# A change to a kernel

A Trainium2 kernel in Tile. Each change is traced through the code before it is run; then its result is given, and at the end why.

## The inputs

From the reference program:

~~~python
D_MODEL = 1024
BATCH = 1
SEQ = 256
DEPTH = 2
HEAD_DIM = 64
DIL_PAIRS = ((128, 1), (512, 4), (2048, 16))
N_DIL_GROUPS = len(DIL_PAIRS)
DIL_HEADS_PER_GROUP = 4
DIL_HEADS = N_DIL_GROUPS * DIL_HEADS_PER_GROUP
SB_HEADS = 4
DIL_WIDTH = DIL_HEADS * HEAD_DIM
SB_WIDTH = SB_HEADS * HEAD_DIM
DIL_OUT_WIDTH = DIL_HEADS_PER_GROUP * HEAD_DIM
N_BRANCHES = 2
IN_COLS = 3 * DIL_WIDTH + 3 * SB_WIDTH + N_BRANCHES * D_MODEL
D_FF = 2816
CONV_WIDTH = 3
ROPE_THETA = 500000.0
ROPE_DIM = HEAD_DIM // 4
Q_BLOCK = 128
NORM_EPS = 1e-5
MAX_POS_OFFSET = 4096
MASK_VALUE = -1e30
CHUNK = 64
N_MEM = 256
EPS = 1e-6
NEG_INF = -1e30
H_A = 8
DH_A = 64
D_LAT = 128
H_IDX = 8
DH_IDX = 64
TOPK_MAX = 256
H_B = 4
DH_B = 64
H_C = 16
H_C_KV = 2
G_C = H_C // H_C_KV
DH_C = 64
WINDOW = 128
WIN_CHUNKS = WINDOW // CHUNK
BAND = (WIN_CHUNKS + 1) * CHUNK
H_X = 4
DH_X = 64
D_FF_2 = 4 * D_MODEL
N_BUCKETS = 32
MAX_DIST = 1024
H_BIAS = H_A + H_B + H_C
N_EVEN = (DEPTH + 1) // 2
N_ODD = DEPTH // 2
def setup_inputs(seed=0):
    out = dict(first_inputs(seed))
    for name, value in second_inputs(seed + 1).items():
        if name != "x":
            out[name + "_2"] = value
    return out
def setup_inputs(seed=0):
    import zlib
    import numpy as np
    out = dict(_drawn_inputs(seed))
    spreads = {}
    factors = {'od_sinks_2': 8.0}
    for name, (base, spread) in spreads.items():
        noise = np.random.default_rng([zlib.crc32(name.encode()), seed]).standard_normal(out[name].shape)
        drawn = base * np.exp(spread * noise) if base else spread * noise
        out[name] = __import__('jax').numpy.asarray(drawn.astype(out[name].dtype))
    for name, factor in factors.items():
        out[name] = (out[name] * factor).astype(out[name].dtype)
    return out
~~~

## The kernel

This version passes the check below. Parts that the changes do not touch are left out, as marked.

~~~python
import math
from contextlib import ExitStack
import numpy as np
import concourse.bass as bass
import concourse.tile as tile
from concourse import mybir
from concourse._compat import with_exitstack
F32 = mybir.dt.float32
F32R = mybir.dt.float32r
I32 = mybir.dt.int32
AF = mybir.ActivationFunctionType
OP = mybir.AluOpType
# ... lines 13 to 15 left out
P = 128
T = 256
D = 1024
KC = D // P
DEPTH = 2
D_FF = 2816
FC = D_FF // P
# ... lines 23 to 30 left out
WB = 8
TCARGS = dict(schedule_with_timeline_sim=True)
SET_EXP = "natural_log_exp_and_others"
V_MIX, V_FFN, V_BG, V_CW, V_CB = 0, 8, 16, 32, 98
# ... lines 35 to 41 left out
EV_Q, EV_C, EV_QI, EV_KI, EV_WI, EV_QB, EV_KB, EV_VB = 0, 512, 640, 1152, 1216, 1224, 1736, 2248
def plan():
    out = []
    def units(name, c0, n, k=KC, C=256, step=4):
        for c in range(c0, c0 + n * C, C):
            for k0 in range(0, k, step):
                out.append((name, k0, min(step, k - k0), c, C))
    def two(name, ca, cb):
        for k0 in range(0, KC, 4):
# ... lines 51 to 64 stand in the diff
            units(f"w_pb{l}", 512 * j, 1, k=2, C=512)
        tail(f"w_out{l}", KC)
        for j in range(11):
            units(f"w_up{l}", 256 * j, 1)
            units(f"w_up{l}", D_FF + 256 * j, 1)
        tail(f"w_down{l}", FC)
    for l in range(DEPTH):
        if l == 0:
            units("xa_wkv0", 0, 1, C=128, step=8)
# ... lines 74 to 94 left out
        units(f"xa_wo{l}", 0, 2, k=2, C=512)
        two(f"w1{l}", 0, 256)
        units(f"w1{l}", 512, 14)
        tail(f"w2{l}", 32)
        if l == 0:
            units("xa_wkv1", 0, 1, C=128, step=8)
    return out
def starts(blocks):
    out = [0]
    for _, _, nk, _, C in blocks:
# ... lines 105 to 111 stand in the diff
    nc = tc.nc
    act, dve, pe, pool = nc.scalar, nc.vector, nc.tensor, nc.gpsimd
    cp = ctx.enter_context(tc.tile_pool(name="const", bufs=1))
    wp = ctx.enter_context(tc.tile_pool(name="wts", bufs=1))
    ap = ctx.enter_context(tc.tile_pool(name="acts", bufs=1))
    pp = ctx.enter_context(tc.tile_pool(name="psum", bufs=1, space=PSUM))
    dp = ctx.enter_context(tc.tile_pool(name="dram", bufs=1, space=DRAM))
    def f(x):
# ... lines 120 to 125 stand in the diff
    def no_sync(later, earlier):
        tc.add_manual_dep(later, earlier.name, mybir.DependencyInfo(
            mybir.DependencyClass.NoSync, mybir.DependencyReason.DATA), reason="table order")
    def table_set(name):
        pre = act.preload_act_table_set(name).ins
        for i in phase["ins"]:
            no_sync(pre, i)
        phase["pre"], phase["ins"] = pre, []
    def actf(*args, **kw):
        i = act.activation(*args, **kw).ins
        no_sync(i, phase["pre"])
        phase["ins"].append(i)
    table_set("trig_and_small")
    W = plan()
    start = starts(W)
    state = {"n": 0, "next": 0, "limit": len(W), "after": None, "sum": None}
    ready = {}
    def prep(i, pieces=1):
        name, k0, nk, c0, C = W[i]
        raw = wp.tile([P, nk, C], F32, tag="raw", name=f"raw{i}", bufs=3)
        src = A["wt"][start[i]:start[i] + P * nk * C].rearrange("(p k c) -> p k c", p=P, k=nk)
# ... lines 147 to 162 stand in the diff
        state["n"] += 1
        ahead()
        return ready.pop(i)
    def ahead():
        while state["next"] < max(state["n"], min(state["limit"], state["n"] + LEAD)):
            prep(state["next"])
            state["next"] += 1
    def hold(on):
        i = state["n"]
        if not on:
            state["limit"] = len(W)
            if i:
                ahead()
            return
# ... lines 177 to 210 stand in the diff
        return slice(c * P, c * P + P)
    def proj_t(name, c0, x, k=KC, tag="mm"):
        ps = bank(tag, "mm")
        for k0 in range(0, k, 4):
            nk = min(4, k - k0)
            w = take(name, c0, k0)
            for kk, c in order(nk):
                mm3(ps[:, c], cut(w[kk], col(c)), x(k0 + kk), start=(k0 + kk == 0 and c == 0),
                    stop=(k0 + kk == k - 1))
        return ps
    def proj_t2(name, ca, cb, x):
        ps = [bank("pT", "mm"), bank("pT", "mm")]
# ... lines 223 to 236 stand in the diff
        for k0 in range(0, k, 8):
            w = take(name, c0, k0)
# ... lines 239 to 263 stand in the diff
    pos = cp.tile([P, 2], I32, name="pos")
    nc.gpsimd.dma_start(pos, A["positions"].rearrange("o (i p) -> p (o i)", p=P))
    nc.scalar.dma_start(vec, A["vecs"])
    nc.sync.dma_start(x[0], xt[:, 0:2])
    prep(0, 2)
    state["next"] = 1
# ... lines 270 to 287 left out
    m_sb = sb("bias", "m_sb")
# ... lines 289 to 292 left out
    def rsqrt(o, ps, which, n=D):
        actf(o, ps, AF.Ln, bias=eps[:, which:which + 1], scale=1.0 / n)
        actf(o, o, AF.Exp, scale=-0.5)
    class Sums:
# ... lines 297 to 300 left out
        def part(self, s, last=False):
            first = self.ps is None
            if first:
                self.ps = bank("ms", "ssum", (T,))
            state["sum"] = pe.matmul(self.ps, ones, s, start=first, stop=last).ins
        def pair(self, src):
            sq = sb("sq", "sq")
            act.activation(sq, src, AF.Square)
            if self.i >= self.n:
                self.part(sq[:, 0])
                self.part(sq[:, 1])
            elif self.acc is None:
                self.acc = sq
            else:
                pool.tensor_tensor(self.acc, self.acc, sq, op=OP.add)
            self.i += 1
            if self.i == self.n:
                fo = sb("row", "fold", (T,))
                pool.tensor_tensor(fo, self.acc[:, 0], self.acc[:, 1], op=OP.add)
                if self.n < 3:
                    self.part(fo)
                else:
                    self.parts.append(fo)
        def chunk(self, src):
            sq = sb("row", "sqc", (T,))
            act.activation(sq, src, AF.Square)
            self.i += 1
            if self.n < 3:
                self.part(sq, last=(self.i == 5))
            elif self.i == 4:
                dve.tensor_tensor(self.parts[0], self.parts[0], sq, op=OP.add)
            else:
                self.parts.append(sq)
        def rows(self, which, o=None):
            r = sb("row", "rstd", (T,)) if o is None else o
# ... lines 336 to 347 left out
            r = sb("sm", "rcol", (2, 2)) if o is None else o
# ... lines 349 to 354 left out
    def bias_load(o, h):
        src = bass.AP(tensor=skew.tensor, offset=skew.offset + h * P * 385 + 127, ap=[[384, P], [1, T]])
        nc.gpsimd.dma_start(o, src)
    def bias_tile(heads, mask=None):
        t = sb("bias", "bias", (len(heads), T))
# ... lines 360 to 366 left out
    def split_half(ps, hi, lo):
        act.activation(hi, ps, AF.Copy)
        dve.tensor_tensor(lo, ps, f(hi), op=OP.subtract)
# ... lines 370 to 374 left out
        s0 = sb("ft", "pT0s")
# ... lines 376 to 381 left out
        s1 = sb("ft", "pT1s", (2, n1))
        act.activation(s1, t1, AF.Copy)
        return s0, s1
    def pv_pair(s0, s1, v, n1):
        o = bank("pv", "pv", (T,))
        for h in range(2):
            oo = o[h * 64:h * 64 + 64]
# ... lines 389 to 391 left out
    def exps(p, mx, cols, scale=1.0, src=None, sinks=None):
        n = len(cols)
        nm = sb("sm", "nm", (n,))
# ... lines 395 to 397 left out
        den = sb("sm", "den", (n,))
        src = p if src is None else src
# ... lines 400 to 403 left out
        rd = sb("sm", "rd", (den.shape[1],))
# ... lines 405 to 409 left out
        live = []
# ... lines 411 to 426 left out
    COLS = [slice(384 * h + TILE[i].start, 384 * h + TILE[i].stop) for h in range(2) for i in range(2)]
# ... lines 428 to 445 left out
    def first_sums():
        ns = Sums()
# ... lines 448 to 459 left out
    posf = sb("sm", "posf", (2,))
    dve.tensor_copy(posf, pos)
    ang = sb("sm", "ang", (2, 8))
    for i in range(2):
        dve.tensor_scalar(ang[:, i], invf, posf[:, i:i + 1], None, op0=OP.mult)
    turns = sb("sm", "turns", (2, 8))
# ... lines 466 to 473 left out
    hang = sb("sm", "hang", (2, 8))
    actf(hang, ang, AF.Sin, scale=0.5)
# ... lines 476 to 481 left out
    def relative_bias():
        onehot = sb("p", "onehot", (512,))
        nc.gpsimd.dma_start(onehot[0:32], A["onehot"])
        ps = bank("ms", "brel", (512,), part=28)
# ... lines 486 to 491 left out
        def copy(h0, n=4):
            src = bass.AP(tensor=bdram.tensor, offset=bdram.offset + h0 * 384, ap=[[384, n], [0, P], [1, 384]])
            dst = bass.AP(tensor=skew.tensor, offset=skew.offset + h0 * P * 385,
                          ap=[[P * 385, n], [385, P], [1, 384]])
            return nc.gpsimd.dma_start(dst, src).ins
        return skew, copy
# ... lines 498 to 507 stand in the diff
                rt = nat[:, i].rearrange("p (h d) -> p h d", h=4)[:, :, 0:16]
                rt = rt.rearrange("p h (b r) -> p h b r", b=2)
                dve.tensor_tensor(ra[:, i], rt, trig[:, 0, i][:, None].to_broadcast([P, 4, 2, 8]), op=OP.mult)
                for b in range(2):
                    dve.tensor_tensor(rb[:, i, :, b], rt[:, :, 1 - b],
                                      trig[:, 1, i, b][:, None].to_broadcast([P, 4, 8]), op=OP.mult)
                dve.tensor_tensor(rt, ra[:, i], rb[:, i], op=OP.add)
            pt = bank("pT", "qT")
# ... lines 516 to 551 stand in the diff
                n = (i + 1) * P
                banks = [[0, 1, 2]] if i == 0 else [[0, 1], [2]]
                p = sb(("ft", "p")[i], "pd", (3 * n,))
                pv = p.rearrange("p (g n) -> p g n", g=3)
                mx = sb("sm", "mx", (2,))
                for b, gs in enumerate(banks):
                    s = bank("sc", "sd", (len(gs), n))
                    for g in gs:
                        pe.matmul(s[:, g - gs[0]], head(qT[g], hh)[:, col(i)], head(kT[g], hh)[:, :n],
                                  start=(g == gs[0]), stop=True, skip_group_check=True)
# ... lines 562 to 570 left out
            t1 = sb("ft", "pd1", (3, P))
# ... lines 572 to 577 left out
            oo = o[(hh % 2) * 64:(hh % 2) * 64 + 64]
# ... lines 579 to 581 left out
            for g in range(3):
                pe.matmul(oo[:, P:], vn[g][:, 1, vs], t1[:, g], start=False, stop=(g == 2),
                          skip_group_check=True)
            put(ya, hh, o)
        def sb_head(hh):
# ... lines 587 to 597 left out
            for c0, c1 in ((0, T), (T, 384)):
                dve.tensor_tensor(a[:, c0:c1], a[:, c0:c1], m_sb[:, 0, :c1 - c0], op=OP.mult)
            pe.matmul(z[:, 0:T], m_tri[:, 0], a[:, 0:T], start=False, stop=False, skip_group_check=True)
            pe.matmul(z[:, P:T], m_tri[:, 1], a[:, T:], start=False, stop=False, skip_group_check=True)
            pe.matmul(z[:, T:], m_tri[:, 0], a[:, T:], start=False, stop=True, skip_group_check=True)
            for c0, c1 in ((0, T), (T, 384)):
                dve.tensor_tensor(b[:, c0:c1], z[:, c0:c1], m_sb[:, 1, :c1 - c0], op=OP.add)
            actf(b, b, AF.Exp, scale=0.125)
            o = bank("pv", "pvs", (T,))
            oo = o[(hh % 2) * 64:(hh % 2) * 64 + 64]
            vs = slice(hh * 64, hh * 64 + 64)
# ... lines 609 to 619 stand in the diff
                (dil_slot, sb_head, dil_slot, sb_head, sb_head, sb_head)[j]((2, 0, 3, 1, 2, 3)[j])
            gates.append(rows_unit(3072 + 256 * j, "gate"))
        table_set("sigmoid_and_others")
        for j in (0, 4, 1, 5, 2, 6, 3, 7):
            for c in range(2):
                actf(gates[j][:, c], gates[j][:, c], AF.Sigmoid, bias=vcol(vb + V_BG + 2 * j + c))
        mixed = Split("hs")
        for j in range(4):
            if j % 2 == 0:
                pa, pb = take(f"w_pa{l}", 256 * j), take(f"w_pb{l}", 256 * j)
            m = []
            for w, y, g, tag in ((pa, ya, gates[j], "mm"), (pb, yb, gates[4 + j], "pT")):
# ... lines 632 to 638 stand in the diff
            pool.tensor_tensor(m[0], m[0], m[1], op=OP.add)
            mixed.add(m[0])
        def residual(w, y, k, gains):
# ... lines 642 to 664 stand in the diff
        table_set(SET_EXP)
        hh = Split("hs")
        for j in range(11):
            o = proj_t(f"w_up{l}", 256 * j, h)
            if j == 0:
                rr = nrm.rows(0)
# ... lines 671 to 673 left out
            a = sb("ft", "fa")
            dve.tensor_tensor(a, o, over(rr), op=OP.mult)
            t = sb("ft", "ftt")
# ... lines 677 to 686 left out
            if l == 0 and 2 <= j < 9:
                pace = pool.tensor_copy(sb("sm", "pace", (1,)), a[:, 0, 0:1]).ins
                no_sync(copy(4 * (j - 2)), pace)
            hh.add(a)
        last = l == DEPTH - 1
        if last:
            mem = []
# ... lines 694 to 700 stand in the diff
                    mn.pair(t)
                else:
                    mn.chunk(t[:, 0])
                    mn.chunk(t[:, 1])
        x, h, nrm = residual(f"w_down{l}", hh, FC, None if last else (lambda c: vcol(V_L1 + V_MIX + c)))
# ... lines 706 to 708 left out
    r1 = nrm.rows(0)
# ... lines 710 to 712 left out
    def mem_operand(l, mem):
        hm = Split("hs")
# ... lines 715 to 722 left out
    def mem_values(l, hm):
        o = proj_n(f"xa_wkv{l}", 256, hm)
        vn = sb("mv", "mv")
# ... lines 726 to 728 left out
    hm = mem_operand(0, mem)
    lprod = sb("sm", "lp", (64,))
    lsum = sb("sm", "ls", (2,))
# ... lines 732 to 744 left out
    def in_order(made):
        for p, q in zip(made, made[1:]):
            no_sync(q, p)
    def operand(make, gains, n=3):
        hn = Split("xs")
        ns = Sums(n)
        steps = {}
        made = []
        for c in range(8):
# ... lines 754 to 760 stand in the diff
                return dve.scalar_tensor_tensor(lo, t, g, f(hi), op0=OP.mult, op1=OP.subtract)
            if c == 0:
                steps.setdefault(c + len(fs), []).append(lambda: hold(False))
            for n, fn in enumerate(fs):
                steps.setdefault(c + n, []).append(fn)
            steps[c + len(fs) - 1].append(split_hi)
            steps.setdefault(c + len(fs), []).append(split_lo)
            def sums(c=c, t=t):
# ... lines 769 to 781 left out
    xn = []
    def final_norm(c):
        if c % 2 == 0:
            xn.append(sb("x", f"x{c // 2}"))
        t, old = xn[c // 2][:, c % 2], x[c // 2][:, c % 2]
        return [lambda: dve.scalar_tensor_tensor(t, old, vcol(V_FIN + c), r1, op0=OP.mult, op1=OP.mult)], t
    mk = sb("mk", "mk")
    state["sum"] = sum1
    mem_keys(0, hm, mk, 0)
# ... lines 791 to 797 stand in the diff
        o0, o1 = proj_t2("ev_in", 1800, 2056, h)
        rr = nrm.rows(1)
        rc = nrm.cols(1)
        r8 = sb("row", "r8", (T,))
# ... lines 802 to 816 stand in the diff
            sq = sb("row", "csq", (T,))
            act.activation(sq, kc[:, 1], AF.Square)
            ps = bank("ms", "cs", (T,))
            pe.matmul(ps, ones, sq, start=True, stop=True)
            rk = sb("row", "rk", (T,))
            rsqrt(rk, ps, 1, n=128)
            dve.scalar_tensor_tensor(kc[:, 1], kc[:, 1], vcol(V_KV), rk, op0=OP.mult, op1=OP.mult)
            split_half(kc[:, 1], lat[:, 0], lat[:, 1])
# ... lines 825 to 836 left out
        def index_scores(hp):
            s = score_banks(lambda m: half(qi[hp // 2], hp % 2, m), lambda m: half(kc, 0, m))
            for hh in range(2):
                hd = 2 * hp + hh
                r = sb("ft", "relu", (384,))
                act.activation(r, s[hh], AF.Relu)
                for i in range(2):
                    n = (i + 1) * P
                    prev = m_chunk[:, T - n:] if hd == 0 else work[i]
# ... lines 846 to 864 stand in the diff
            for it in range(first, last):
                for i in range(2):
                    dve.max(out=m8[i], in_=work[i])
# ... lines 868 to 871 left out
        def diff_pair(hp):
            pl, dens = [], []
# ... lines 874 to 878 left out
                mx = sb("sm", "mx", (4,))
# ... lines 880 to 886 left out
            for hh in range(2):
                p, rd = pl[hh], inverse(dens[hh])
                dve.tensor_scalar(rd[:, 2:4], rd[:, 2:4], nlam, None, op0=OP.mult)
                for i in range(2):
                    c0, c1 = COLS[i], COLS[2 + i]
                    dve.tensor_scalar(p[:, c1], p[:, c1], rd[:, 2 + i:3 + i], None, op0=OP.mult)
                    dve.scalar_tensor_tensor(p[:, c0], p[:, c0], rd[:, i:i + 1], p[:, c1], op0=OP.mult, op1=OP.add)
            s0, s1 = lay_p(lambda hh, i, kt: pcol(pl[hh])(0, i, kt), P)
            yield
            o = bank("pv", "pvb")
            for hh in range(2):
                vs = col(hh)
                pe.matmul(o[:, hh], vb[hp][:, 0, vs], s0[:, hh], start=(hh == 0), stop=False, skip_group_check=True)
# ... lines 900 to 906 stand in the diff
            for hh in range(2):
                pe.matmul(ps[:, hh], ones, sq[:, hh], start=(hh == 0), stop=True, skip_group_check=True)
# ... lines 909 to 915 stand in the diff
            s = score_banks(lambda m: half(q, hp % 2, m), lambda m: half(ka[hp // 2], hp % 2, m))
            p = sb("p", "pa", (768,))
            mx = sb("sm", "mx", (4,))
            bs = sb("p", "bs", (768,))
            for n, c in enumerate(COLS):
                m, i = n // 2, n % 2
                state["pool"] = pool.tensor_tensor(bs[:, c], bt[:, m, T - (i + 1) * P:], work[i], op=OP.add).ins
            for n, c in enumerate(COLS):
                dve.tensor_tensor_reduce(p[:, c], s[n // 2][:, TILE[n % 2]], bs[:, c], 1.0, -3e38, op0=OP.add,
                                         op1=OP.max, accum_out=mx[:, n:n + 1])
            den = exps(p, mx, COLS)
            yield
            normalise(p, inverse(den), COLS)
# ... lines 929 to 936 stand in the diff
                  lambda: index_scores(2), lambda: index_scores(3),
                  diff_pair(1), lambda: choose(0, 8), latent_kv, "step", lambda: dsa_operands(1288), "step",
                  lambda: dsa_operands(1544), "step", *[dsa_pair(hp) for hp in range(4)]])
        return "ev_out", o_all
    def odd(h, nrm):
        o0, o1 = proj_t2("od_in", 1024, 0, h)
        rr = nrm.rows(1)
        r8 = sb("row", "r8", (T,))
        dve.tensor_scalar(r8, rr, 0.125, None, op0=OP.mult)
        kv = scaled(o0, rr, "kv")
        qs = [scaled(o1, r8, "qo")]
# ... lines 948 to 954 stand in the diff
            qs.append(scaled(proj_t("od_in", 256 * j, h), r8, "qo"))
        W_ = 386
        at = [0, 129, W_, W_ + 129]
        full = [slice(a, a + n) for a, n in zip(at, (129, 257, 129, 257))]
        cols = [slice(a, a + n) for a, n in zip(at, (128, 256, 128, 256))]
        def pair(ch):
            j, c = ch // 2, ch % 2
            bt = bias_tile([12 + ch, 20 + ch], m_band)
            p = sb("p", "po", (2 * W_,))
            pool.tensor_copy(p.rearrange("p (h c) -> p h c", h=2)[:, :, 128::257],
                             sink4[:, ch].rearrange("p (h i) -> p h i", h=2))
            s = score_banks(lambda m: half(qs[j], c, m), lambda m: half(kv, 0, m))
            mx = sb("sm", "mx", (4,))
            for n, cc in enumerate(cols):
                m, i = n // 2, n % 2
                dve.tensor_tensor_reduce(p[:, cc], s[m][:, TILE[i]], bt[:, m, T - (i + 1) * P:], 1.0, -3e38,
                                         op0=OP.add, op1=OP.max, accum_out=mx[:, n:n + 1])
            den = exps(p, mx, full, sinks=sink4[:, ch])
            yield
            normalise(p, inverse(den), cols)
            s0, s1 = lay_p(lambda hd, i, kt: p[:, at[2 * hd + i] + 128 * kt:at[2 * hd + i] + 128 * kt + 128], P)
# ... lines 976 to 984 stand in the diff
                seq.append(lambda j=j: more(j + 1))
            seq += [pair(2 * j), pair(2 * j + 1)]
        pipeline(seq)
        return "od_out", o_all
    def cross(h, nrm, l, mv, hm):
# ... lines 990 to 996 stand in the diff
            for m in range(2):
                s = bank(("sc", "mm")[c], "sx", (512,))
                for i in range(2):
                    pe.matmul(s[:, XC[i]], half(q, c, m)[:, col(i)], half(mk, c, m), start=(i == 0),
                              stop=True, skip_group_check=True)
                ss.append(s)
            yield
# ... lines 1004 to 1010 stand in the diff
                normalise(p, inverse(den), XC)
            yield
# ... lines 1013 to 1025 stand in the diff
            self.dve = eng == "dve"
        def scale(self, o, i, c):
            if self.dve:
                dve.tensor_scalar(o, i, self.gains(c), None, op0=OP.mult)
            else:
                act.activation(o, i, AF.Copy, scale=self.gains(c))
        def pair(self, j, ps):
            self.sums.pair(ps)
            y = sb("ft", "y")
            for c in range(2):
                self.scale(y[:, c], ps[:, c], 2 * j + c)
            self.ys.append(y)
        def chunk(self, c, ps):
            if c == 6:
# ... lines 1040 to 1045 stand in the diff
            if c % 2 == 0:
                xn.append(sb("x", f"x{c // 2}"))
            t = xn[c // 2][:, c % 2]
            yc = y.ys[c // 2][:, c % 2]
            if c in POOLED:
                pool.tensor_tensor(yc, yc, r, op=OP.mult)
            return ([] if c in POOLED else [lambda: dve.tensor_tensor(yc, yc, r, op=OP.mult)]) + [
                    lambda: dve.tensor_tensor(t, old[c // 2][:, c % 2], yc, op=OP.add)], t
        return make
    for l in range(DEPTH):
        name, oo = even(h, nrm) if l == 0 else odd(h, nrm)
# ... lines 1057 to 1069 stand in the diff
                t = sb("p", f"mem{j}")
                nc.sync.dma_start(t, mt[:, 2 * j:2 * j + 2])
                mem.append(t)
        y = Output(lambda c: gain2(l, 3, c), 0, "dve")
        hold(True)
        w = [take(f"xa_wo{l}", 0), take(f"xa_wo{l}", 512)]
        banks = [bank(t, "mm") for t in ("mm", "mm", "sc", "sc")]
# ... lines 1077 to 1083 stand in the diff
                if k and c >= 6:
                    y.chunk(c, outs[c])
        xn = []
        h, nrm = operand(close(y, y.sums.rows(1)), lambda c: gain2(l, 4, c))
        x = xn
        hh = Split("hs")
        for j in range(16):
            if j == 0:
                os = proj_t2(f"w1{l}", 0, 256, h)
            o = os[j] if j < 2 else proj_t(f"w1{l}", 256 * j, h)
            if j == 0:
                rr = nrm.rows(1)
            t = sb("ft", "mr_")
            dve.scalar_tensor_tensor(t, o, 0.0, over(rr), op0=OP.max, op1=OP.mult)
# ... lines 1098 to 1104 stand in the diff
            r = y.sums.rows(1)
            mk = sb("mk", "mk")
            mem_keys(1, hm, mk, 0)
            h, nrm = operand(close(y, r), lambda c: gain2(l + 1, 0, c))
            x = xn
        else:
            ot = out.rearrange("(k p) t -> p k t", p=P)
            r = y.sums.rows(1)
            for j, eng in ((3, pool), (0, dve), (1, dve), (2, dve)):
                t = y.ys[j]
                eng.tensor_tensor(t, t, over(r), op=OP.mult)
                eng.tensor_tensor(t, t, x[j], op=OP.add)
                nc.sync.dma_start(ot[:, 2 * j:2 * j + 2], t)
    assert state["n"] == len(W)
def host_layout(inp):
    n = {k: np.asarray(v) for k, v in inp.items()}
    c = np.ascontiguousarray
    A = {"xT": c(n["x"][0].T), "memT": c(n["mem_2"][0].T), "positions": c(n["positions"])}
    for l in range(DEPTH):
        for a, b in (("w_in", "w_in"), ("w_pa", "w_proj_a"), ("w_pb", "w_proj_b"), ("w_out", "w_out"), ("w_up", "w_up"),
# ... lines 1125 to 1130 stand in the diff
    vb = ev[:, EV_VB:]
    qb, kb = ev[:, EV_QB:EV_KB], ev[:, EV_KB:EV_VB]
    A["ev_in"] = c(np.concatenate([ki, ki, ev[:, EV_C:EV_QI], vb[:, :256], wi[:, :4], vb[:, 256:], wi[:, 4:],
                                   ev[:, EV_QI:EV_KI], ev[:, EV_Q:EV_C], qb[:, :256], kb[:, :256], qb[:, 256:],
                                   kb[:, 256:]], axis=1))
    A["ev_uk"] = c(n["ev_a_w_uk_2"][0].reshape(512, 128).T)
    A["ev_uv"] = c(n["ev_a_w_uv_2"][0].transpose(1, 0, 2).reshape(128, 512))
    A["ev_out"] = c(np.roll(n["ev_w_out_2"][0], 512, axis=0))
# ... lines 1139 to 1142 left out
    W = plan()
    start = starts(W)
    A["wt"] = np.empty(start[-1], np.float32)
    for i, (name, k0, nk, c0, C) in enumerate(W):
# ... lines 1147 to 1164 left out
def shape_constants():
    f4 = np.float32
    C = {"ident": np.eye(P, dtype=f4)}
    C["invf"] = np.tile((500000.0 ** (-np.arange(0, 16, 2) / 16.0)).astype(f4), (P, 1))
# ... lines 1169 to 1189 left out
def kernel(**inputs):
# ... lines 1191 to 1195 left out
    arrays, A = {}, {}
    for name, a in host_layout(inputs).items():
        arrays[f"in_{name}_dram"] = a
        A[name] = nc.dram_tensor(f"in_{name}_dram", a.shape, _mybir.dt.from_np(a.dtype), kind="ExternalInput").ap()
# ... lines 1200 to 1204 left out
~~~

## The check

Each version is built for the chip and then run in the instruction-level simulator with its race detector on. The run must end, and the outputs must be finite and agree with the reference within bounds. A version can fail by a data race, a semaphore race, a deadlock, NaN or inf, wrong values, a read of memory that it has not written, or a refusal by the build. The simulator fills memory that was never written with NaN and refuses most reads of bytes that still belong to an earlier tile. Tile gives a tile its slot at its first write; tiles of one tag take their slots in the order in which the code first writes them, while other ready work may be reordered; a deadlock over slots is found when the kernel is built.

## Change 1, to the kernel above

~~~diff
--- before.py
+++ after.py
@@ -51,14 +51,11 @@
             for c in (ca, cb):
                 out.append((name, k0, 4, c, 256))
     def tail(name, k):
-        units(name, 0, 3, k=k)
-        units(name, 768, 2, k=k, C=128, step=8)
+        units(name, 0, 8, k=k, C=128, step=8)
     for l in range(DEPTH):
         w = f"w_in{l}"
-        units(w, 768, 3)
-        units(w, 0, 3)
-        units(w, 1536, 3)
-        units(w, 2304, 3)
+        units(w, 0, 5, C=512, step=2)
+        units(w, 2560, 2)
         units(w, 3072, 8)
         for j in range(2):
             units(f"w_pa{l}", 512 * j, 1, k=2, C=512)
@@ -105,7 +102,7 @@
         out.append(out[-1] + P * nk * C)
     return out
 POOLED = (3, 5, 7)
-BUFS = {"x": 5, "xs": 8, "hs": 32, "ft": 7, "sq": 2, "p": 6, "bias": 3, "row": 4, "sm": 16, "mk": 2, "mv": 2,
+BUFS = {"x": 5, "xs": 4, "hs": 16, "ft": 7, "sq": 2, "p": 6, "bias": 3, "row": 4, "sm": 16, "mk": 2, "mv": 2,
         "mm": 2, "sc": 2, "pT": 2, "pv": 1, "ms": 1}
 @with_exitstack
 def net(ctx, tc, A, out):
@@ -120,6 +117,15 @@
         return x.bitcast(F32)
     def sb(tag, name, shape=(2, T), dt=F32):
         return ap.tile([P] + list(shape), dt, tag=tag, name=name, bufs=BUFS[tag])
+    halves = {}
+    def single(group, name):
+        if group in halves:
+            return halves.pop(group)
+        t = ap.tile([P, 2, 2, T], F32, tag="hs", name=name, bufs=BUFS["hs"])
+        halves[group] = t[:, 1]
+        return t[:, 0]
+    def split_pair(tag, name):
+        return ap.tile([P, 2, 2, T], F32R, tag=tag, name=name, bufs=BUFS[tag])
     def bank(tag, name, shape=(2, T), part=P):
         return pp.tile([part] + list(shape), F32, tag=tag, name=name, bufs=BUFS[tag])
     phase = {"pre": None, "ins": []}
@@ -147,16 +153,13 @@
         for a in range(0, nk, max(1, nk // pieces)):
             nc.sync.dma_start(raw[:, a:a + max(1, nk // pieces)], src[:, a:a + max(1, nk // pieces)])
         h = max(1, nk // 2)
-        his, los = [], []
+        ready[i] = []
         for a, b in ((0, h), (h, nk)):
             if a < b:
-                hi = wp.tile([P, b - a, C], F32R, tag="hi", name=f"hi{i}", bufs=WB)
-                lo = wp.tile([P, b - a, C], F32R, tag="lo", name=f"lo{i}", bufs=WB)
-                act.activation(hi, raw[:, a:b], AF.Copy)
-                dve.tensor_tensor(lo, raw[:, a:b], f(hi), op=OP.subtract)
-                his += [hi[:, k] for k in range(b - a)]
-                los += [lo[:, k] for k in range(b - a)]
-        ready[i] = list(zip(his, los))
+                w = wp.tile([P, 2, b - a, C], F32R, tag="w", name=f"w{i}", bufs=WB)
+                act.activation(w[:, 0], raw[:, a:b], AF.Copy)
+                dve.tensor_tensor(w[:, 1], raw[:, a:b], f(w[:, 0]), op=OP.subtract)
+                ready[i] += [w[:, :, k] for k in range(b - a)]
     def take(name, c0, k0=0):
         i = state["n"]
         assert (W[i][0], W[i][3], W[i][1]) == (name, c0, k0), (W[i], name, c0, k0)
@@ -177,34 +180,37 @@
         while i < len(W) and W[i][0] == W[state["n"]][0]:
             i += 1
         state["limit"] = i
+    def mm(o, a, b, start, stop):
+        i = pe.matmul(o, a, b, start=start, stop=stop, skip_group_check=True).ins
+        if state["after"] is not None:
+            no_sync(i, state["after"])
     def mm3(o, l, r, start, stop=True):
-        terms = ((l[0], r[0]), (l[0], r[1]), (l[1], r[0]))
-        for n, (a, b) in enumerate(terms):
-            i = pe.matmul(o, a, b, start=start and n == 0, stop=stop and n == 2, skip_group_check=True).ins
-            if state["after"] is not None:
-                no_sync(i, state["after"])
+        for n, (a, b) in enumerate(((0, 0), (1, 0), (0, 1))):
+            mm(o, l[:, a], r[:, b], start and n == 0, stop and n == 2)
+    def mm3_wide(o, l, r, start, stop):
+        mm(o, l[:, 0], r, start, False)
+        mm(o[:, 0:T], l[:, 1], r[:, 0], False, stop)
     def cut(w, s):
-        return w[0][:, s], w[1][:, s]
+        return w[:, :, s]
     class Split:
         def __init__(self, tag):
             self.tag = tag
             self.pairs = []
         def __call__(self, k):
-            hi, lo = self.pairs[k // 2]
-            return hi[:, k % 2, :], lo[:, k % 2, :]
+            return self.pairs[k // 2][:, k % 2]
         def new(self):
-            self.pairs.append((sb(self.tag, "xh", dt=F32R), sb(self.tag, "xl", dt=F32R)))
+            self.pairs.append(split_pair(self.tag, "xh"))
             return self.pairs[-1]
         def add(self, src):
-            hi, lo = self.new()
-            act.activation(hi, src, AF.Copy)
-            dve.tensor_tensor(lo, src, f(hi), op=OP.subtract)
+            t = self.new()
+            act.activation(t[:, :, 0], src, AF.Copy)
+            dve.tensor_tensor(t[:, :, 1], src, f(t[:, :, 0]), op=OP.subtract)
         def chunk(self, k, src, gain, eng=None):
             if k % 2 == 0:
                 self.new()
-            hi, lo = self(k)
-            act.activation(hi, src, AF.Copy, scale=gain)
-            (eng or dve).scalar_tensor_tensor(lo, src, gain, f(hi), op0=OP.mult, op1=OP.subtract)
+            t = self(k)
+            act.activation(t[:, 0], src, AF.Copy, scale=gain)
+            (eng or dve).scalar_tensor_tensor(t[:, 1], src, gain, f(t[:, 0]), op0=OP.mult, op1=OP.subtract)
     def order(nk):
         return [(k, c) for k2 in range(0, nk, 2) for c in range(2) for k in range(k2, min(nk, k2 + 2))]
     def col(c):
@@ -223,14 +229,14 @@
         for k0 in range(0, KC, 4):
             ws = [take(name, c, k0) for c in (ca, cb)]
             for kk in range(4):
-                xh, xl = x(k0 + kk)
+                r = x(k0 + kk)
                 for part, terms in ((0, (0, 1)), (1, (0,))):
                     for u in range(2):
                         for c in range(2):
                             for t in terms:
-                                pe.matmul(ps[u][:, c], ws[u][kk][t][:, col(c)], (xh, xl)[part],
-                                          start=(k0 + kk == 0 and c == 0 and part == 0 and t == 0),
-                                          stop=(k0 + kk == KC - 1 and part == 1), skip_group_check=True)
+                                mm(ps[u][:, c], ws[u][kk][:, t, col(c)], r[:, part],
+                                   start=(k0 + kk == 0 and c == 0 and part == 0 and t == 0),
+                                   stop=(k0 + kk == KC - 1 and part == 1))
         return ps
     def proj_c(name, c0, x, k=KC, tag="mm"):
         ps = bank(tag, "mm", (T,))
@@ -239,25 +245,36 @@
             for kk in range(min(8, k - k0)):
                 mm3(ps, w[kk], x(k0 + kk), start=(k0 + kk == 0), stop=(k0 + kk == k - 1))
         return ps
+    def proj_wide(name, c0, x, k, tag):
+        ps = bank(tag, "mw")
+        for k0 in range(0, k, 8):
+            w = take(name, c0, k0)
+            for kk in range(min(8, k - k0)):
+                mm3_wide(ps.rearrange("p a t -> p (a t)"), w[kk], x(k0 + kk), start=(k0 + kk == 0),
+                         stop=(k0 + kk == k - 1))
+        return ps
     def proj_n(name, c0, x, C=256, tag="mm"):
         if C <= 256:
             ps = bank(tag, "mm")
             outs = [ps[:, 0], ps[:, 1]]
         else:
-            outs = [bank("mm", "mm", (C,)), bank("mm", "mm", (C,))]
-        for k0 in range(0, KC, 4):
+            outs = [bank(tag, "mm", (C,)), bank(tag, "mm", (C,))]
+        step = 2 if C > 260 else 4
+        for k0 in range(0, KC, step):
             w = take(name, c0, k0)
-            for kk, i in order(4):
+            for kk, i in order(step):
                 k = k0 + kk
                 mm3(outs[i], cut(x(k), col(i)), w[kk], start=(k == 0 and (i == 0 or C > 256)), stop=(k == KC - 1))
         return outs
-    def proj_tail(name, x, k, on_pair, on_chunk, tags=("mm",) * 5):
-        for j in range(3):
-            if j == 2:
+    def proj_tail(name, x, k, on_part, tags=("mm", "sc", "mm", "sc", "mm", "sc", "mm", "sc")):
+        for c in range(8):
+            if c == 4:
                 hold(True)
-            on_pair(j, proj_t(name, 256 * j, x, k, tags[j]))
-        for c in (6, 7):
-            on_chunk(c, proj_c(name, 128 * c, x, k, tags[c - 3]))
+            if c < 7:
+                ps = proj_wide(name, 128 * c, x, k, tags[c])
+                on_part(c, ps[:, 0], ps[:, 1])
+            else:
+                on_part(c, proj_c(name, 128 * c, x, k, tags[c]), None)
     xt = A["xT"].rearrange("(k p) t -> p k t", p=P)
     x = [sb("x", f"x{j}") for j in range(4)]
     vec = cp.tile([P, N_VEC], F32, name="vec")
@@ -498,10 +515,7 @@
     for l in range(DEPTH):
         vb = l * V_L1
         w_in = f"w_in{l}"
-        def rope_unit(o):
-            nat = sb("ft", "nat")
-            for i in range(2):
-                act.activation(nat[:, i], o[i], AF.Copy, scale=rc[:, i, 0:1])
+        def rope_unit(nat):
             ra = sb("sm", "ra", (2, 4, 2, 8))
             rb = sb("sm", "rb", (2, 4, 2, 8))
             for i in range(2):
@@ -516,36 +530,43 @@
             for c in range(2):
                 for i in range(2):
                     tr(pt[:, c, col(i)], nat[:, i, col(c)])
-            s = sb("hs", "qTs")
+            s = single("rope", "qTs")
             act.activation(s, pt, AF.Copy)
             return s
-        def nat_unit(c0):
-            o = proj_n(w_in, c0, h)
-            nat = sb("hs", "vnat")
+        def nat_units(u, o, dests):
             for i in range(2):
-                act.activation(nat[:, i], o[i], AF.Copy, scale=rc[:, i, 0:1])
-            return nat
+                for d, s in zip(dests, (slice(0, 256), slice(256, 512))):
+                    act.activation(d[:, i], o[i][:, s], AF.Copy, scale=rc[:, i, 0:1])
+            return dests
+        def unit(u):
+            return proj_n(w_in, 512 * u, h, C=512, tag=("mm", "sc")[u % 2])
         def rows_unit(c0, nm):
             o = proj_t(w_in, c0, h)
-            s = sb("hs", nm)
+            s = single(nm[:3], nm)
             dve.tensor_tensor(s, o, over(rr), op=OP.mult)
             return s
-        o = proj_n(w_in, 768, h)
+        o = unit(0)
         if l == 0:
             nrm = first_sums()
         rc = nrm.cols(0)
         rr = nrm.rows(0)
-        kT = [rope_unit(o)] + [rope_unit(proj_n(w_in, 768 + 256 * g, h)) for g in (1, 2)]
-        qT = [rope_unit(proj_n(w_in, 256 * g, h)) for g in range(3)]
-        vn = [nat_unit(1536 + 256 * g) for g in range(3)]
-        ya = [sb("hs", "yah", dt=F32R), sb("hs", "yal", dt=F32R)]
-        yb = [sb("hs", "ybh", dt=F32R), sb("hs", "ybl", dt=F32R)]
+        qk = []
+        for u in range(3):
+            if u:
+                o = unit(u)
+            qk += [rope_unit(n) for n in nat_units(u, o, [sb("ft", "nat"), sb("ft", "nat")])]
+        kT, qT = qk[:3], qk[3:]
+        vn = []
+        for u in (3, 4):
+            vn += nat_units(u, unit(u), [single("vnat", "vnat"), single("vnat", "vnat")])
+        sv = vn.pop()
+        ya, yb = split_pair("hs", "ya"), split_pair("hs", "yb")
         def head(t, hh):
             return half(t, hh // 2, hh % 2)
         def put(y, hh, o):
             r0 = (hh % 2) * 64
             s = slice(r0, r0 + 64)
-            split_half(o[s], y[0][s, hh // 2], y[1][s, hh // 2])
+            split_half(o[s], y[s, hh // 2, 0], y[s, hh // 2, 1])
         def dil_slot(hh):
             ps_p = []
             for i in range(2):
@@ -609,11 +630,10 @@
             pe.matmul(oo, sv[:, 0, vs], b[:, 0:T], start=True, stop=False, skip_group_check=True)
             pe.matmul(oo[:, P:], sv[:, 1, vs], b[:, T:], start=False, stop=True, skip_group_check=True)
             put(yb, hh, o)
-        sq = rows_unit(2304, "sbq")
+        sq = rows_unit(2560, "sbq")
         dil_slot(0)
-        sk = rows_unit(2560, "sbk")
+        sk = rows_unit(2816, "sbk")
         dil_slot(1)
-        sv = nat_unit(2816)
         gates = []
         for j in range(8):
             if j < 6:
@@ -632,7 +652,7 @@
                 o = bank(tag, "mm")
                 for c in range(2):
                     for k in range(2):
-                        mm3(o[:, c], cut(w[k], col(2 * (j % 2) + c)), (y[0][:, k], y[1][:, k]),
+                        mm3(o[:, c], cut(w[k], col(2 * (j % 2) + c)), y[:, k],
                             start=(k == 0 and c == 0), stop=(k == 1))
                 dve.tensor_tensor(g, o, g, op=OP.mult)
                 m.append(g)
@@ -642,23 +662,20 @@
             hn = Split("xs") if gains is not None else None
             ns = Sums()
             xn = []
-            def on_pair(j, ps):
-                t = sb("x", f"x{j}")
-                dve.tensor_tensor(t, x[j], ps, op=OP.add)
-                xn.append(t)
-                ns.pair(t)
-                if hn is not None:
-                    for c in range(2):
-                        hn.chunk(2 * j + c, t[:, c], gains(2 * j + c))
-            def on_chunk(c, ps):
-                if c == 6:
-                    xn.append(sb("x", "x3"))
-                t = xn[3][:, c % 2]
-                dve.tensor_tensor(t, x[3][:, c % 2], ps, op=OP.add)
+            def on_part(c, a, b):
+                if c % 2 == 0:
+                    xn.append(sb("x", f"x{c // 2}"))
+                t = xn[c // 2][:, c % 2]
+                dve.tensor_tensor(t, x[c // 2][:, c % 2], a, op=OP.add)
+                if b is not None:
+                    dve.tensor_tensor(t, t, b, op=OP.add)
+                if c < 6 and c % 2:
+                    ns.pair(xn[c // 2])
                 if hn is not None:
                     hn.chunk(c, t, gains(c))
-                ns.chunk(t)
-            proj_tail(w, y, k, on_pair, on_chunk)
+                if c >= 6:
+                    ns.chunk(t)
+            proj_tail(w, y, k, on_part)
             hold(False)
             return xn, hn, ns
         x, h, nrm = residual(f"w_out{l}", mixed, KC, lambda c: vcol(vb + V_FFN + c))
@@ -694,7 +711,7 @@
             mt = A["memT"].rearrange("(k p) t -> p k t", p=P)
             mn = Sums()
             for j in range(4):
-                t = sb("hs", f"mem{j}")
+                t = single("mem", f"mem{j}")
                 nc.sync.dma_start(t, mt[:, 2 * j:2 * j + 2])
                 mem.append(t)
                 if j < 3:
@@ -754,7 +771,7 @@
             fs, t = make(c)
             if c % 2 == 0:
                 hn.new()
-            (hi, lo), g = hn(c), gains(c)
+            (hi, lo), g = (hn(c)[:, 0], hn(c)[:, 1]), gains(c)
             def split_hi(hi=hi, t=t, g=g):
                 act.activation(hi, t, AF.Copy, scale=g)
             def split_lo(hi=hi, lo=lo, t=t, g=g):
@@ -791,7 +808,7 @@
     h, nrm = operand(final_norm, lambda c: gain2(0, 0, c))
     x = xn
     def scaled(o, r, nm):
-        s = sb("hs", nm)
+        s = single(nm if nm[1] != "b" else "qkb", nm)
         dve.tensor_tensor(s, o, over(r), op=OP.mult)
         return s
     def even(h, nrm):
@@ -802,15 +819,15 @@
         dve.tensor_scalar(r8, rr, 0.125, None, op0=OP.mult)
         qb, kb = [scaled(o0, r8, "qb")], [scaled(o1, rr, "kb")]
         qa, qi, ka, va = [], [], [], []
-        vb = [sb("hs", "vb0"), sb("hs", "vb1")]
+        vb = [single("vb", "vb0"), single("vb", "vb1")]
         wi = cp.tile([P, 2, 8], F32, name="wi")
         work = [cp.tile([P, (i + 1) * P], F32, name=f"work{i}") for i in range(2)]
         m8 = [cp.tile([P, 8], F32, name=f"m8{i}") for i in range(2)]
         o_all = Split("hs")
         for n in range(4):
             o_all.new()
-        kc = sb("hs", "kc")
-        lat = sb("hs", "lat", dt=F32R)
+        kc = single("kc", "kc")
+        lat = split_pair("hs", "lat")[:, 0]
         def index_keys():
             o = proj_t("ev_in", 0, h)
             dve.tensor_tensor(kc, o, over(rr), op=OP.mult)
@@ -846,19 +863,18 @@
                     dve.scalar_tensor_tensor(work[i], r[:, TILE[i]], wi[:, i, hd:hd + 1], prev, op0=OP.mult,
                                              op1=OP.add)
         def latent_kv():
-            pl = (lat[:, 0], lat[:, 1])
             uk, uv = take("ev_uk", 0), take("ev_uv", 0)
             for j in range(2):
                 o = bank("mm", "mm")
                 for c in range(2):
-                    mm3(o[:, c], cut(uk[0], col(2 * j + c)), pl, start=(c == 0))
-                t = sb("hs", "ka")
+                    mm3(o[:, c], cut(uk[0], col(2 * j + c)), lat, start=(c == 0))
+                t = single("ka", "ka")
                 act.activation(t, o, AF.Copy)
                 ka.append(t)
             for i in range(2):
                 o = bank("mm", "mm", (512,))
-                mm3(o, cut(pl, col(i)), uv[0], start=True)
-                t = sb("hs", "va", (512,))
+                mm3(o, cut(lat, col(i)), uv[0], start=True)
+                t = single("va", "va").rearrange("p a t -> p (a t)")
                 act.activation(t, o, AF.Copy)
                 va.append(t)
         def choose(first, last):
@@ -900,7 +916,7 @@
                 pe.matmul(o[:, hh, P:], vb[hp][:, 1, vs], s1[:, hh], start=False, stop=True, skip_group_check=True)
             sq = sb("ft", "obsq")
             act.activation(sq, o, AF.Square)
-            on = sb("hs", "obn")
+            on = single("kc", "obn")
             act.activation(on, o, AF.Copy, scale=sub)
             yield
             ps = bank("ms", "obs")
@@ -909,7 +925,7 @@
             ro = sb("ft", "obr")
             rsqrt(ro, ps, 1, n=128)
             dve.tensor_tensor(on, on, ro, op=OP.mult)
-            split_half(on, *o_all.pairs[hp])
+            split_half(on, o_all.pairs[hp][:, :, 0], o_all.pairs[hp][:, :, 1])
         def dsa_pair(hp):
             bt = bias_tile([2 * hp, 2 * hp + 1])
             q = qa[hp // 2]
@@ -929,8 +945,8 @@
             s0, s1 = lay_p(pcol(p), P)
             yield
             o = pv_pair(s0, s1, lambda m, kt: va[kt][:, (2 * hp + m) * 64:(2 * hp + m) * 64 + 64], P)
-            hi, lo = o_all.pairs[2 + hp // 2]
-            split_half(o, hi[:, hp % 2], lo[:, hp % 2])
+            t = o_all.pairs[2 + hp // 2][:, hp % 2]
+            split_half(o, t[:, 0], t[:, 1])
         pipeline([diff_pair(0), index_keys, "step", lambda: index_queries(776), "step", lambda: index_queries(1032),
                   lambda: diff_values(0), "step", lambda: diff_values(1), "step",
                   lambda: index_scores(0), lambda: index_scores(1), lambda: diff_operands(2312),
@@ -948,7 +964,7 @@
         pt = bank("ms", "vT", (2, P))
         for i in range(2):
             tr(pt[:, i], kv[:, 1, col(i)])
-        vn = sb("hs", "vodd", (2, P))
+        vn = single("kv", "vodd")[:, :, 0:P]
         act.activation(vn, pt, AF.Copy)
         o_all = Split("hs")
         def more(j):
@@ -976,9 +992,9 @@
             yield
             if c == 0:
                 o_all.new()
-            hi, lo = o_all.pairs[j]
+            t = o_all.pairs[j][:, c]
             o = pv_pair(s0, s1, lambda m, kt: vn[:, kt, m * 64:m * 64 + 64], P)
-            split_half(o, hi[:, c], lo[:, c])
+            split_half(o, t[:, 0], t[:, 1])
         seq = []
         for j in range(4):
             if j < 3:
@@ -990,7 +1006,7 @@
         q = proj_t(f"xa_wq{l}", 0, h)
         rr = nrm.rows(1)
         q = scaled(q, rr, "qx")
-        hi, lo = sb("hs", "oxh", dt=F32R), sb("hs", "oxl", dt=F32R)
+        ox = split_pair("hs", "ox")
         XC = [slice(0, 256), slice(256, 512)]
         def pair(c):
             ss, ps_p, rds = [], [], []
@@ -1004,7 +1020,7 @@
             for s in ss:
                 mx = sb("sm", "mx", (2,))
                 dve.tensor_reduce(mx, s.rearrange("p (i n) -> p i n", i=2), axis=AX.X, op=OP.max)
-                p = sb("hs", "px", (512,))
+                p = single("px", "px").rearrange("p a t -> p (a t)")
                 rds.append(exps(p, mx, XC, scale=0.125, src=s))
                 ps_p.append(p)
             for p, den in zip(ps_p, rds):
@@ -1013,13 +1029,13 @@
             s0, s1 = lay_p(lambda m, i, k: ps_p[m][:, 256 * i + 128 * k:256 * i + 128 * k + 128], T)
             yield
             o = pv_pair(s0, s1, lambda m, k: mv[:, k, (2 * c + m) * 64:(2 * c + m) * 64 + 64], T)
-            split_half(o, hi[:, c], lo[:, c])
+            split_half(o, ox[:, c, 0], ox[:, c, 1])
         a, b = pair(0), pair(1)
         for n, g in enumerate((a, b, a, a, b, a, b, b)):
             if l == 1 and n == 1:
                 mv = mem_values(1, hm)
             next(g, None)
-        return hi, lo
+        return ox
     class Output:
         def __init__(self, gains, n=3, eng=None):
             self.gains, self.sums, self.ys = gains, Sums(n), []
@@ -1040,6 +1056,22 @@
                 self.ys.append(sb("ft", "y"))
             self.sums.chunk(ps)
             self.scale(self.ys[3][:, c % 2], ps, c)
+        def part(self, c, a, b):
+            if b is None:
+                self.chunk(c, a)
+                return
+            if c % 2 == 0:
+                self.ys.append(sb("ft", "y"))
+            y = self.ys[c // 2]
+            act.activation(y[:, c % 2], b, AF.Copy)
+            dve.tensor_tensor(y[:, c % 2], a, y[:, c % 2], op=OP.add)
+            if c == 6:
+                self.sums.chunk(y[:, 0])
+                self.scale(y[:, 0], y[:, 0], c)
+            elif c % 2:
+                self.sums.pair(y)
+                for i in range(2):
+                    self.scale(y[:, i], y[:, i], c - 1 + i)
     def close(y, r):
         old = list(x)
         def make(c):
@@ -1057,13 +1089,13 @@
         y = Output(lambda c: gain2(l, 1, c), 2)
         if l == 0:
             mv = mem_values(0, hm)
-        proj_tail(name, oo, KC, y.pair, y.chunk, ("mm", "mm", "sc", "mm", "sc"))
+        proj_tail(name, oo, KC, y.part)
         r = y.sums.rows(1)
         mem_keys(l, hm, mk, 1)
         xn = []
         h, nrm = operand(close(y, r), lambda c: gain2(l, 2, c), 0)
         x = xn
-        hi, lo = cross(h, nrm, l, mv, hm)
+        ox = cross(h, nrm, l, mv, hm)
         if l == 0:
             mem = []
             for j in range(4):
@@ -1077,7 +1109,7 @@
         outs = [banks[c // 2][:, c % 2] for c in range(7)] + [bank("pv", "mm", (T,))]
         for k in range(2):
             for c in range(8):
-                mm3(outs[c], cut(w[c // 4][k], col(c % 4)), (hi[:, k], lo[:, k]),
+                mm3(outs[c], cut(w[c // 4][k], col(c % 4)), ox[:, k],
                     start=(k == 0 and (c % 2 == 0 or c == 7)), stop=(k == 1))
                 if k and c % 2 and c < 6:
                     y.pair(c // 2, banks[c // 2])
@@ -1098,7 +1130,7 @@
             act.activation(t, t, AF.Square)
             hh.add(t)
         y = Output(lambda c: gain2(l, 5, c))
-        proj_tail(f"w2{l}", hh, 32, y.pair, y.chunk)
+        proj_tail(f"w2{l}", hh, 32, y.part)
         xn = []
         if l + 1 < DEPTH:
             hm = mem_operand(1, mem)
@@ -1125,6 +1157,8 @@
                      ("w_down", "w_down"), ("xa_wq", "xa_wq_2"), ("xa_wkv", "xa_wkv_2"), ("xa_wo", "xa_wo_2"),
                      ("w1", "mlp_w1_2"), ("w2", "mlp_w2_2")):
             A[f"{a}{l}"] = c(n[b][l])
+        A[f"w_in{l}"] = c(np.concatenate([n["w_in"][l][:, s:e] for s, e in (
+            (768, 1536), (0, 768), (1536, 2304), (2816, 3072), (2304, 2816), (3072, 5120))], axis=1))
     ev = n["ev_w_in_2"][0]
     ki = ev[:, EV_KI:EV_WI]
     wi = ev[:, EV_WI:EV_QB]
~~~

### Trace

1. The diff, hunk by hunk.
   - `plan`: `tail` becomes 8 units of C=128, step 8. The first 2560 columns of `w_in` become 5 units of C=512, step 2.
   - `BUFS`: `xs` 8→4, `hs` 32→16.
   - New `single` (packs two [2,T] halves per `hs` tile, keyed by group in `halves`) and `split_pair` ([P,2,2,T]).
   - `prep`: `hi`/`lo` become one tile, tag `w`, 8 buffers.
   - `mm3`, `mm3_wide`, `cut`, `Split`, `proj_t2`: new hi/lo indexing.
   - `proj_wide`, `proj_n`, `proj_tail`: PSUM tags `mm` and `sc`.
   - Layer loop: `rope_unit`, `nat_units`, `rows_unit`, `ya`/`yb`, `put`.
   - `residual` `on_part`; `mem`, `scaled`, `kc`, `lat`, `ka`, `va`, `obn`, `vodd`, `px`, `ox` move to `single`/`split_pair`.
   - `Output.part`; its callers; host column order of `w_in`.

2. Do the weight units match the takes? `units(w, 0, 5, C=512, step=2)` gives columns 0, 512, 1024, 1536, 2048, each at k0 = 0, 2, 4, 6. `proj_n` with C=512 sets `step = 2` and takes k0 = 0, 2, 4, 6 at `512 * u`. Then 2560 and 2816 go to `sbq` and `sbk`, and 3072 onward to the gates. The host order puts 768:1536 at 0, 0:768 at 768, 1536:2304 at 1536, 2816:3072 at 2304 and 2304:2816 at 2560. So u=0 gives k0,k1; u=1 k2,q0; u=2 q1,q2; u=3 v0,v1; u=4 v2,sv. `qk[:3]`, `qk[3:]` and `vn.pop()` agree with that.

3. Sizes in `prep`. C=256, nk=4: h=2, a tile holds 2·2·256·4 = 4096 bytes. C=128, nk=8: 2·4·128·4 = 4096. C=512, nk=2: 2·1·512·4 = 4096. Each unit makes two tiles, as before, and 8 of them equal the old 8 + 8 of 2048. For `w_down` the last unit has k = 22−16 = 6 and h=3. Space is unchanged; `hs` is 32·2048 = 16·4096 likewise.

4. Is `mm3_wide` right arithmetically and in PSUM? The first matmul writes w_hi·[x_hi, x_lo] into 512 fp32 columns, one 2 KiB bank, with `start` at k=0. The second adds w_lo·x_hi to columns 0:256. The Trainium skill's PSUM page says a matmul without `first_mm` adds where the bit is set, and the first matmul set it on all 512 columns. Both consumers then add `a` and `b`. In `Output.part`, `b` is copied to SBUF first, so VectorE reads one PSUM tensor; in `on_part` the two PSUM adds are separate instructions. This holds.

5. Does the `xs` pool still carry its load? One operand holds four `split_pair` tiles, and 4 slots are given; before it was eight of 8. The new operand is written only after the old one's projections, and none of those needs the new one. No cycle.

6. Which `single` groups end with an odd count? A tile made by `single` stays live until the last access to either half, because both halves are views of one tile and its slot frees only after all its accessors.
   - `rope`: 6 per layer, even. `vnat`: 4. `gat`: 8. `mem`: 4. `px`: 4 per call. `qo`: 4. `kv` with `vodd`: 2.
   - `vb`, `ka`, `va`: 2 each. `kc`: `kc`, `obn`, `obn` is 3; the spare half is never asked for again, so it delays nothing.
   - `sbq` and `sbk`: `nm[:3]` gives two distinct groups, one call per layer. Layer 0 leaves `halves["sbq"]` and `halves["sbk"]`, and layer 1 pops them.
   - `qx`: `q = scaled(q, rr, "qx")`; `nm[1]` is "x", so the group is "qx", called once per `cross`. `cross` runs for l=0 and for l=1, so the second half is popped in the second call.

7. Do the held `sbq`/`sbk` tiles block anything? Between the two layers stand `mixed` (4 tiles) and the first `hh` (11 tiles). 11 + 2 = 13, under 16. In the attention part: rope 3, vnat 2, ya and yb 2, sbq and sbk 2, gates 4 make 13; `mixed` wants 4 more, 17, but rope and vnat tiles free when the heads finish, which needs nothing of `mixed`. This closes.

8. Does `even` fit? With `hm` 4, `qkb` 2, `qi` 1, `qa` 1, `ka` 1, `va` 1, `vb` 1, `o_all` 4, `kc` 2 and `lat` 1 there are 18 in all, but `o_all` pairs 2 and 3 are first written in `dsa_pair`, after `diff_pair` has freed `qkb` and `vb`. The exact text of some makers is left out; the printed lines show no cycle.

9. Does the held `qx` tile block anything? Its first half is written in `cross` at l=0; its second half is written and read in `cross` at l=1. Between these lies the l=0 MLP: `hh = Split("hs")`, `for j in range(16)`, each trip ending in `hh.add(t)`, which makes one `split_pair` in `hs`. Sixteen tiles are made. With one `hs` slot held by `qx`, 15 are left.
   - j=0: `hh` takes its first slot; by j=14 it has 15, and with `qx` all 16 slots are taken, even if everything else is already released.
   - j=15: the sixteenth pair needs a release.

10. Can one of the 15 `hh` tiles free early? `proj_tail(f"w2{l}", hh, 32, y.part)` runs chunk c=0 over k=0..31, so it reads pair 15 before it is done, and every pair is read again for c=1 to c=7. Pair 0's last reader is in chunk 7, on TensorE after chunk 0's matmuls that read pair 15. So no `hh` tile frees before pair 15 is written.

11. Can `qx` free early? Its last accessors are the l=1 `scaled` write and the l=1 score matmuls. Those need `odd`'s output, which needs `operand(close(y, r), ...)` after the l=0 `w2`, which needs pair 15. The cycle is: pair 15 waits for a slot; slots wait for `w2` or for `cross` 1; both wait for pair 15. Before the change `qx` was its own tile, freed after `cross` 0, and 32 slots held exactly 16·2. Nothing in the printed lines clears `halves`.

12. Weighing. The arithmetic, column order, PSUM use and weight sizes hold. The `hs` demand of 17 live tiles against 16 slots in the l=0 MLP does not depend on the schedule, and such a cycle over slots is found when the kernel is built, before any simulated value. The forecast is a deadlock over `hs` slots.

Verdict before the run: it deadlocks (chance of passing: 4 in 100).

### Result

The version deadlocked.

~~~text
DeadlockException: Deadlock detected!
Tile bias_13321 (needed by I-13322, InstDMACopy from kernel.py::374) is waiting for a slot of tag 'bias' (without tag= or offset=, a tile's tag is its name) of pool 'acts' (bufs=3); all of that tag's slots are held by bias_13135, bias_13160, bias_13270.
Tile po_13274 (needed by I-13275, InstTensorCopy from kernel.py::980) is waiting for a slot of tag 'p' of pool 'acts' (bufs=6); all of that tag's slots are held by mem0_10650, mem1_10652, mem2_10654, mem3_10656, po_13139, po_13164.
Tile xh_11955 (needed by I-11956, InstActivation from kernel.py::206) is waiting for a slot of tag 'hs' of pool 'acts' (bufs=16); all of that tag's slots are held by qx_10547, xh_10955, xh_10961, xh_11032, xh_11103, xh_11174, xh_11245, xh_11316, xh_11387, xh_11458, xh_11529, xh_11600, xh_11671, xh_11742, xh_11813, xh_11884.
Tile mw_12365 (needed by I-12374, InstMatmult from kernel.py::184) is waiting for a slot of tag 'mm' of pool 'psum' (bufs=2); all of that tag's slots are held by mw_11958, mw_12161.
Tile w330_12288 (needed by I-12289, InstActivation from kernel.py::160) is waiting for a slot of tag 'w' of pool 'wts' (bufs=8); all of that tag's slots are held by w315_11893, w319_12012, w323_12112, w327_12215, w328_12236, w328_12239, w329_12264, w329_12267.
Tile raw333_12366 (needed by I-12367, InstDMACopy from kernel.py::154) is waiting for a slot of tag 'raw' of pool 'wts' (bufs=3); all of that tag's slots are held by raw330_12286, raw331_12310, raw332_12334.
If the tiles on a line above must be live at the same time, raise bufs= for their tag or give some of them another tag.
  line 1235, in kernel: with _tile.TileContext(nc, **TCARGS) as tc:
~~~

## Trying a fix

Steps 9 to 11 found this: `qx_10547` holds one of 16 `hs` slots, fifteen `xh` tiles the rest, and `xh_11955` is the sixteenth pair. A repair must end `qx` within its `cross`. The same slip, in `sbq` and `sbk`, wants one shared group.

~~~diff
--- before.py
+++ after.py
@@ -543,5 +543,5 @@
         def rows_unit(c0, nm):
             o = proj_t(w_in, c0, h)
-            s = single(nm[:3], nm)
+            s = single(nm[:2], nm)
             dve.tensor_tensor(s, o, over(rr), op=OP.mult)
             return s
@@ -1007,4 +1007,5 @@
         rr = nrm.rows(1)
         q = scaled(q, rr, "qx")
+        halves.pop("qx")
         ox = split_pair("hs", "ox")
         XC = [slice(0, 256), slice(256, 512)]
~~~

Dropping the spare half lets `qx` free after its own scores, so sixteen `hh` pairs meet sixteen slots. Layer 1 takes a fresh tile, with `hm`, `px` and `ox` well under 16. `sbq` and `sbk` now fill one tile per layer, and the eight gates still fill four. No printed group then spans layers. The remaining risk is zero slack in the MLP, or wrong values or a race that the failed build hid. Chance of passing: 85 in 100.

The patched version passed the check.

The run confirms that the patched version passes the check, though it was not run on a chip. The patch cures the fault for the check by ending each `qx` tile within its own `cross`. It gives up the packing of `qx`, whose second half stays unused. The try's "must" is too strict: a seventeenth `hs` slot, at 4096 bytes per partition, would also meet the 17 live tiles, but it was not tried, and the printed lines do not show whether the space is there. The `sbq` and `sbk` hunk was not tested alone, and the reported deadlock does not call for it, since neither tile is among the holders.

## Why change 1 failed

The deciding rule is Tile's: a slot frees only after the last access to any view of its tile, and a parked half that a later call pops counts as such a view. Before the change `sb("hs", nm)` gave each `scaled` call its own tile, so the query's slot did not wait for layer 1, and the 16 pairs of `hh` filled exactly the 32 slots.

On a chip. The build stops while the instructions are being ordered, so no program exists and nothing reaches a chip.

The trace in hindsight. Steps 9 to 11 decided it, from step 6's finding that group `qx` is asked for once per `cross`.

One count is loose and one is false. Step 1, which repeats the argument n of `units`, is loose: "8 units of C=128" are 8 column blocks, giving 8, 24 or 32 plan entries for k = 8, 22, 32; "5 units of C=512" are 20 entries. Step 3: "Each unit makes two tiles" fails for `ev_uk` and `ev_uv`, which have 128 rows, so nk=1 and one tile; and its "as before" holds only per tag, since a unit with two pieces used to make two `hi` and two `lo` tiles.

Step 8's sum of 18 rests on left-out makers (`qi`, `qa`, the second `qkb` pair), as it partly says. The first result bears out step 7: no `sbq` or `sbk` tile stands among the holders. The patched version passed, so no second fault showed behind the first.

To carry over. When separate tiles are packed as halves of one tile through a keyed store, count the requests per key in each call or layer: an odd count parks a half, and if a later call asks for it, the slot is kept until that later use ends. Then add such slots to the demand of every phase between, and compare the sum with `bufs`.
